# A change to a kernel

A Trainium2 kernel in raw Bass. Each change is traced through the code before it is run; then its result is given, and at the end why.

## The inputs

From the reference program:

~~~python
D_MODEL = 1024
BATCH = 1
SEQ = 256
DEPTH = 2
GRID_W = 64
N_Q_HEADS = 8
N_KV_HEADS = 2
HEAD_DIM = 64
Q_BLOCK = 128
ROPE_THETA = 10000.0
ATTN_WIDTH = N_Q_HEADS * HEAD_DIM
KV_WIDTH = N_KV_HEADS * HEAD_DIM
SGU_GROUPS = 8
SGU_WIDTH = 512
SGU_GROUP_DIM = SGU_WIDTH // SGU_GROUPS
SGU_CHUNK = 128
Q_END = ATTN_WIDTH
K_END = Q_END + KV_WIDTH
V_END = K_END + KV_WIDTH
Z_END = V_END + 2 * SGU_WIDTH
GA_END = Z_END + D_MODEL
IN_COLS = GA_END + D_MODEL
N_EXPERTS = 64
TOP_K = 8
N_GROUPS = 8
TOPK_GROUPS = 4
EXPERT_FF = 256
SHARED_FF = 256
ROUTED_SCALE = 2.5
MOE_BLOCK = 128
ALPHA = (2 * DEPTH) ** 0.25
BETA = (8 * DEPTH) ** -0.25
CTX_LEN = 256
N_MIXERS = 2
N_ATT = (DEPTH + 1) // 2
N_RWKV = DEPTH // 2
ATT_Q_HEADS = D_MODEL // HEAD_DIM
ATT_KV_HEADS = ATT_Q_HEADS // 4
ATT_GROUP = ATT_Q_HEADS // ATT_KV_HEADS
WINDOW = 128
BLOCK = 128
ROPE_BASE = 10000.0
RWKV_HEADS = D_MODEL // HEAD_DIM
DECAY_LORA = 64
ICLR_LORA = 64
GATE_LORA = 128
D_FF = 4 * D_MODEL
def setup_inputs(seed=0):
    out = dict(first_inputs(seed))
    for name, value in second_inputs(seed + 1).items():
        if name != "x":
            out[name + "_2"] = value
    return out
def setup_inputs(seed=0):
    import zlib
    import numpy as np
    out = dict(_drawn_inputs(seed))
    spreads = {}
    factors = {'q_scale': 8.0,
     'k_scale': 8.0,
     'sgu_ln_g': 8.0,
     'sgu_ln_b': 8.0,
     'b_spatial': 8.0,
     'w_branch_a': 2.785,
     'att_q_gain_2': 8.0,
     'att_k_gain_2': 8.0,
     'att_sink_2': 8.0,
     'rwkv_w1_2': 5.009,
     'rwkv_w2_2': 4.826,
     'rwkv_gn_g_2': 2.769,
     'rwkv_gn_b_2': 28.036}
    for name, (base, spread) in spreads.items():
        noise = np.random.default_rng([zlib.crc32(name.encode()), seed]).standard_normal(out[name].shape)
        drawn = base * np.exp(spread * noise) if base else spread * noise
        out[name] = jnp.asarray(drawn.astype(out[name].dtype))
    for name, factor in factors.items():
        out[name] = (out[name] * factor).astype(out[name].dtype)
    return out
~~~

## The kernel

This version passes the check below. Parts that the changes do not touch are left out, as marked.

~~~python
import math
from itertools import chain, groupby
from contextlib import ExitStack
import numpy as np
import concourse.bass as bass
from concourse import mybir
from concourse.alu_op_type import AluOpType as ALU
ACT = mybir.ActivationFunctionType
F32 = mybir.dt.float32
F32R = mybir.dt.float32r
AX = mybir.AxisListType.X
ALPHA = 4.0 ** 0.25
# ... lines 13 to 21 left out
NQ = NR // 2
# ... lines 23 to 45 left out
        self.sem, self.at, self.n = sem, at, 0
    def __call__(self, key=None, by=1):
# ... lines 48 to 57 left out
        self.tiles, self.of = tiles, {}
        self.restart()
    def restart(self):
        self.freed, self.turn, self.among = [() for _ in self.tiles], 0, range(8)
    def take(self, key, *freed):
        i = self.among[self.turn % len(self.among)]
        self.turn += 1
        return self.hold(i, key, *freed)
    def hold(self, i, key, *freed):
        old, self.freed[i], self.of[key] = self.freed[i], freed, self.tiles[i]
        return self.tiles[i], old
class Slots:
    def __init__(self, tiles, places, landed):
        self.places, self.tiles, self.landed, self.of, self.at = places, tiles, landed, {}, {}
        self.restart()
    def restart(self):
        self.used, self.turn, self.size = [() for _ in self.tiles], 0, NRING
    def take(self, key, used):
        i = self.turn % self.size
        self.turn = i + 1
        old, self.used[i], self.of[key], self.at[key] = self.used[i], used, self.tiles[i], self.places[i]
        return i, self.tiles[i], old
# ... lines 80 to 91 left out
    def act(self, out, in_, func, key=None, bias=0.0, scale=1.0, accum=None):
        more = {} if accum is None else {"accum_out": accum}
        self.e.wait_ge(*self.done.now())
        self.e.activation(out, in_, func, bias=bias, scale=scale, **more).then_inc(*self.done(key))
    def cp(self, out, in_, key=None):
        self.act(out, in_, ACT.Copy, key)
    def fma(self, out, in_, scale, bias, key=None):
        self.act(out, in_, ACT.Identity, key, bias=bias, scale=scale)
# ... lines 100 to 102 left out
    def tt(self, out, a, b, op, key=None):
        self.e.wait_ge(*self.done.now())
        self.e.tensor_tensor(out, a, b, op).then_inc(*self.done(key))
    def stt(self, out, a, s, b, op0, op1, key=None):
        self.e.wait_ge(*self.done.now())
        self.e.scalar_tensor_tensor(out, a, s, b, op0, op1).then_inc(*self.done(key))
    def ts(self, out, a, s1, s2, op0, op1, key=None):
# ... lines 110 to 112 left out
    def fma(self, out, in_, scale, bias, key=None):
        self.ts(out, in_, scale, bias, ALU.mult, ALU.add, key)
    def red(self, out, a, op, key=None):
        self.e.wait_ge(*self.done.now())
        self.e.tensor_reduce(out, a, AX, op).then_inc(*self.done(key))
    def rcp(self, out, a, key=None):
        self.e.wait_ge(*self.done.now())
        self.e.reciprocal(out, a).then_inc(*self.done(key))
    def cp(self, out, a, key=None):
        self.e.wait_ge(*self.done.now())
        self.e.tensor_copy(out, a).then_inc(*self.done(key))
    def ms(self, out, value, key=None):
        self.e.wait_ge(*self.done.now())
        self.e.memset(out, value).then_inc(*self.done(key))
    def top8(self, out, a, key=None):
        self.e.wait_ge(*self.done.now())
        self.e.max(out, a).then_inc(*self.done(key))
    def drop8(self, out, vals, a, imm, key=None):
        self.e.wait_ge(*self.done.now())
        self.e.match_replace(out, vals, a, imm).then_inc(*self.done(key))
    def bns(self, out, a, key=None):
        self.e.wait_ge(*self.done.now())
        self.e.bn_stats(out, a).then_inc(*self.done(key))
    def bna(self, out, a, key=None):
        self.e.wait_ge(*self.done.now())
        self.e.bn_aggr(out, a).then_inc(*self.done(key))
    def scan(self, out, a, b, key=None):
        self.e.wait_ge(*self.done.now())
        self.e.tensor_tensor_scan(out, a, b, 0.0, ALU.mult, ALU.add).then_inc(*self.done(key))
def bc(a, dim, n):
    dims = [list(d) for d in a.ap]
    dims.insert(dim, [0, n])
    return bass.AP(a.tensor, a.offset, dims)
# ... lines 146 to 148 left out
    ins = None
    for i, (a, b) in enumerate(pairs):
        ins = pe.matmul(out, a, b, start=start and i == 0, stop=stop and i == len(pairs) - 1)
    return ins
def program(nc, D, out):
    ctx = ExitStack()
    with ctx:
        def sb(name, n):
            return ctx.enter_context(nc.sbuf_tensor(name, [128, n], F32))
        at = Values()
# ... lines 159 to 165 left out
        XS = sb("XS", 2048)
        ident = sb("ident", 128)
        ones = sb("ones", 128)
        eps5 = sb("eps5", 1)
        eps6 = sb("eps6", 1)
# ... lines 171 to 182 left out
        psum = Banks([ctx.enter_context(nc.psum_tensor(f"ps{i}", [128, 512], F32)) for i in range(8)])
# ... lines 184 to 187 left out
        made = signal("pe_made")
# ... lines 189 to 198 left out
        VO = D["voff"]
        rw, rb, ltri, tri = (routing[:, i:j] for i, j in ((0, 512), (512, 576), (576, 640), (640, 832)))
        gate = [gates[:, 0:1024], gates[:, 1024:2048]]
        cr = condr[:, :].rearrange("p (k c) -> p k c", k=8)
        mv2 = mod2[:, :].rearrange("p (l v k s) -> p l v k s", l=2, v=6, k=8)
        XC = gates
        X = [XS[:, :].rearrange("p (k t) -> p k t", k=8), XC[:, :].rearrange("p (k t) -> p k t", k=8)]
# ... lines 206 to 209 left out
        def vec(name, n=8):
            o = VO[name]
            return vecs[:, o:o + n]
        def keep_warm(pe, b, n):
            for _ in range(n):
                pe.matmul(b[:, 0:256], ident[:, :], condr[:, 0:256], start=True, stop=True)
# ... lines 216 to 222 left out
        def load(sp, key, used, src, parts=None, also=()):
            i, tile, old = weights.take(key, [used, *also])
            for use in old:
                sp.wait_ge(*at[use])
            if i >= NRING + NAPART and weights.fresh is not None:
                ended(sp, weights.fresh, "pe", "act", "dve")
                weights.fresh = None
            dst = tile[:, 0:src.shape[1]] if parts is None else tile.rearrange("p (a b) -> p a b", a=parts)
            sp.dma_start(dst, src).then_inc(*weights.landed[i](key, 16))
        def freed(pe, old):
            for key in old:
                reach(pe, *at[key])
        def reach(pe, sem, n):
            if reached.get(sem, 0) < n:
                pe.wait_ge(sem, n)
                reached[sem] = n
        VECTORS = [(0, v) for v in range(6)] + [(1, v) for v in range(6)]
        FROM = (2, 8, 12)
# ... lines 241 to 981 left out
        ACC = 4
# ... lines 983 to 1002 left out
        def rounds(l):
            for p in range(-1, NR):
                Q = (p + 3) // 2 if p % 2 else (p + 2) // 2
# ... lines 1006 to 1012 left out
        def expert_rows(eng, name, l, e, first=FIRST):
# ... lines 1014 to 1037 left out
        def moe_pe(pe, l):
# ... lines 1039 to 1121 left out
            for p, new, Q, ks in rounds(l):
# ... lines 1123 to 1159 left out
                if p < 0:
                    places()
                    for i in range(4):
                        _, old = psum.hold(ACC + i, ("sum", l, i), ("sum out", l, i))
# ... lines 1164 to 1178 left out
                def block():
                    for e in range(64):
                        for t in range(2):
                            _, old = psum.hold((p % 2, 2)[t], ("over gu", l, e, t), ("over h", l, e, t))
# ... lines 1183 to 1210 left out
                if new == SHARE:
                    _, old = psum.hold(p % 2, ("shared up", l), ("shared h", l, 1))
# ... lines 1213 to 1308 left out
        def moe_dve(dve, l):
# ... lines 1310 to 1319 left out
            both = E.HX[:, 512:768].rearrange("p (g r c) -> p g r c", g=16, r=2)
            sums = E.HX[:, 0:512].rearrange("p (g d c) -> p g d c", g=16, d=4)
# ... lines 1322 to 1401 left out
            for p, new, Q, ks in rounds(l):
# ... lines 1403 to 1436 left out
                if new == SHARE:
                    dve.wait_ge(*at["shared a", l])
                    dve.wait_ge(*at["shared up", l])
# ... lines 1440 to 1443 left out
                    dve.wait_ge(*at["shared turned", l])
# ... lines 1445 to 1450 left out
            for nh in range(2):
                dve.wait_ge(*at["added", l, NR - 1, nh])
# ... lines 1453 to 1456 left out
            for t in range(2):
# ... lines 1458 to 1461 left out
                dve.wait_ge(*at["ln root", ("moe", l), t])
# ... lines 1463 to 1466 left out
        def norm_pe(pe, key, s, sq, *waits):
# ... lines 1468 to 1470 left out
            group(pe, b[:, 0:256], [(ones[:, :], sq[:, k, :]) for k in range(8)]).then_inc(*made((key, "squares", s)))
        def norm_act(act, do, key, l, which, s, sq, R, AB, dst_of, *waits):
# ... lines 1473 to 1478 left out
        def norm_root(act, do, key, s, R):
            act.wait_ge(*at[key, "squares", s])
            do.act(R, psum.of[key, "squares", s][:, 0:256], ACT.Sqrt, (key, "root", s), bias=eps6[:, 0:1],
                   scale=1.0 / 1024)
        def norm_scale(act, do, key, l, which, s, sq, AB, dst_of):
            ab = AB[:, s * 8:s * 8 + 8]
            act.wait_ge(*at[key, "scaled", s])
# ... lines 1486 to 1490 left out
        def norm_factor(dve, do, key, l, which, s, R, AB):
            ab = AB[:, s * 8:s * 8 + 8]
            do.stt(ab, mv2[:, l, 3 * which + 1, :, s], 1.0, vec(f"n{which + 1}g{l}"), ALU.add, ALU.mult)
            dve.wait_ge(*at[key, "root", s])
# ... lines 1495 to 1500 left out
        def eighths_act(act, do, key, l, which, streams, m, added):
            for k in range(8):
                act.wait_ge(*at[*added, k])
                if k == 0:
                    do.act(m.Rs[streams[0]][:, 0:1], eps6[:, 0:1], ACT.Sqrt)
                for s in streams:
                    do.act(m.sq[s][:, k, :], X[s][:, k, :], ACT.Square, (key, "squared", s, k))
            for s in streams:
                norm_root(act, do, key, s, m.Rs[s])
            for k in range(1, 8, 2):
                for s in streams:
                    act.wait_ge(*at[key, "scaled", s, k // 2])
                    do.fma(m.dst_of(s, k), m.sq[s][:, k, :], m.AB[:, s * 8 + k:s * 8 + k + 1],
                           mv2[:, l, 3 * which, k, s:s + 1], (key, "normed", s, k))
        def eighths_pe(pe, key, streams, m):
            banks = []
            for s in streams:
                b, old = psum.take((key, "squares", s), (key, "root", s))
                freed(pe, old)
                banks.append(b)
            for k in range(8):
                for s, b in zip(streams, banks):
                    reach(pe, *at[key, "squared", s, k])
                    ins = pe.matmul(b[:, 0:256], ones[:, :], m.sq[s][:, k, :], start=k == 0, stop=k == 7)
                    if k == 7:
                        ins.then_inc(*made((key, "squares", s)))
        def eighths_dve(dve, do, key, l, which, streams, m):
            for s in streams:
                norm_factor(dve, do, key, l, which, s, m.Rs[s], m.AB)
            for q in range(4):
                f = slice(2 * q, 2 * q + 2)
                for s in streams:
                    do.tt(m.sq[s][:, f, :], X[s][:, f, :], bc(m.Rs[s], 1, 2), ALU.mult, (key, "scaled", s, q))
                for s in streams:
                    k = 2 * q
                    do.fma(m.dst_of(s, k), m.sq[s][:, k, :], m.AB[:, s * 8 + k:s * 8 + k + 1],
                           mv2[:, l, 3 * which, k, s:s + 1], (key, "normed", s, k))
        def normed(eng, key, s):
            eng.wait_ge(*at[key, "normed", s, 6])
            eng.wait_ge(*at[key, "normed", s, 7])
# ... lines 1541 to 1547 left out
        PRODUCTS = (1, 2, 6, 7, 5, 3, 4)
        FREES = {1: "t1", 2: "c11", 3: "c12", 4: "c21", 5: "c22", 6: "u2", 7: "u3"}
        PAIRS = [[(s, j) for s in streams for j in range(16)] for streams in ((1, 0), (0,))]
        class MlpMemory:
            def __init__(self, nseg):
                self.n = nseg * 128
                if nseg == 2:
                    x, ring, tokens, ab, left, temps, ctx_, rs, raw1 = (
# ... lines 1556 to 1559 left out
                else:
                    tokens, sq, rs, ab, x, ring, left, temps, rows, spread, diag = (
# ... lines 1562 to 1580 left out
            def dst_of(self, s, k):
                j, e = k // 2, k % 2
                part = self.raw[j // self.per][:, e, :, j % self.per, :]
# ... lines 1584 to 1591 left out
            def half(self, kk, h):
                return self.h1[h][:, kk, :] if self.n == 256 else self.h1[0][:, kk, h * 128:h * 128 + 128]
        MLP = [MlpMemory(2), MlpMemory(1)]
# ... lines 1595 to 1599 left out
        def mlp_sp(sp, pump, l):
# ... lines 1601 to 1606 left out
            for m, (s, j) in enumerate(PAIRS[l]):
                load(sp, ("mlp2", l, m), out_done(l, m), D["mlp2"][l, j])
                if s:
                    later_sp(sp, 16 + m)
        def hidden_left(l, i, p, j):
            k = weights.of["mlp1", l, i].rearrange("p (j e c n) -> p j e c n", j=4, e=2, c=2)
# ... lines 1613 to 1626 stand in the diff
                    reach(pe, *at["sums", l, i, p])
# ... lines 1628 to 1635 stand in the diff
            s, j = PAIRS[l][n]
            m, w = MLP[l], weights.of["mlp2", l, n].rearrange("p (e h c) -> p e h c", e=2, h=2)
            h, ring = m.h1[s], m.ring[n % 2]
            left = [v[:, j % 2 * 128:j % 2 * 128 + 128] for v in m.left[n // 2 % 2]]
            t0, t1 = slice(0, 128), slice(128, 256)
            operands = {1: (h[:, 2 * j, t0], w[:, 0, 0, :]), 2: (h[:, 2 * j + 1, t0], w[:, 1, 0, :]), 3: (left[2], w[:, 1, 1, :]),
# ... lines 1642 to 1645 left out
            for p, seat in zip(PRODUCTS, seats):
                if j == 0:
                    _, old = psum.hold(seat, ("p", l, "out", s, p), (FREES[p], l, "out", s))
# ... lines 1649 to 1670 left out
        def rows_pe(pe, n):
# ... lines 1672 to 1674 left out
            for i in range(4):
# ... lines 1676 to 1679 left out
                else:
                    t, h = divmod(n - 2, 2)
                    ins = pe.transpose(b[:, o], X[0][:, 4 * h + i, t * 128:t * 128 + 128], ident[:, :])
            ins.then_inc(*made(("rows", n)))
        def mlp_pe(pe, pump, l, nseg):
# ... lines 1685 to 1693 stand in the diff
            psum.among = ((psum.turn + 7) % 8,)
            for n, (s, j) in enumerate(PAIRS[l]):
# ... lines 1696 to 1699 left out
                if l == 0 and n == 21:
                    eighths_pe(pe, ("scan", 1), [1], R)
                if l and 1 <= n < 7:
                    rows_pe(pe, n - 1)
                out_pe(pe, l, n, seats)
            psum.turn, psum.among = psum.among[0], range(8)
# ... lines 1706 to 1712 stand in the diff
                    h = h[:, 2 * i:2 * i + 2, :]
                    do.act(h, h, ACT.Relu)
                    do.act(h, h, ACT.Square, ("squared", l, i) if k == nseg - 1 else None)
            def first_term(key, t1):
# ... lines 1717 to 1737 left out
        def combined_dve(dve, do, key, t1, u, c11, c12, c21, c22):
# ... lines 1739 to 1742 left out
            dve.wait_ge(*at["t1", *key])
# ... lines 1744 to 1762 left out
        def mlp_pool(pool, l, before):
            do = VectorSteps(pool, filled)
            pool.wait_ge(*at[*before])
            for i in range(16):
                sums_pool(pool, do, l, i)
        def right_dve(dve, do, l, n):
            w = weights.of["mlp2", l, n].rearrange("p (e h c) -> p e h c", e=2, h=2)
            t1, t2, t4 = MLP[l].ring[n % 2]
# ... lines 1771 to 1776 left out
        def left_dve(dve, do, l, q):
# ... lines 1778 to 1780 left out
            dve.wait_ge(*at["squared", l, j + 1])
# ... lines 1782 to 1787 left out
        def tokens_dve(dve, do, l, nseg):
            m = MLP[l]
            for s in range(nseg):
                dve.wait_ge(*at[("mlp", l), "normed", s, 7])
            parts = [(r, *(t[q] for t in m.tokens)) for q, r in enumerate(m.raw)]
            for r, t1, t2, t4 in parts:
                do.tt(t1, r[:, 0, 1], r[:, 0, 0], ALU.subtract)
            for r, t1, t2, t4 in parts:
                do.tt(t2, r[:, 1, 1], t1, ALU.subtract, ("tokens", l, 6) if r is m.raw[-1] else None)
            for r, t1, t2, t4 in parts:
                do.tt(r[:, 0, 1], r[:, 1, 1], r[:, 0, 1], ALU.subtract, ("tokens", l, 7) if r is m.raw[-1] else None)
            for r, t1, t2, t4 in parts:
                do.tt(t4, t2, r[:, 1, 0], ALU.subtract, ("tokens", l, 4) if r is m.raw[-1] else None)
            if at.counting:
                at.known["tokens", l, 5] = at["tokens", l, 6]
        def back_dve(dve, do, s, q):
            dve.wait_ge(*at["back", s, q])
            for kk in range(2):
                k = 2 * q + kk
                x = X[s][:, k, :]
                do.stt(x, psum.of["back", s, q][:, kk * 256:kk * 256 + 256], mv2[:, 0, 5, k, s:s + 1], x, ALU.mult, ALU.add,
                       ("mlp added", 0, s, k))
        def mlp_dve(dve, pump, l, nseg, before):
            do, m, pairs = VectorSteps(dve, formed), MLP[l], PAIRS[l]
# ... lines 1812 to 1819 stand in the diff
                    right_dve(dve, do, l, i - 14)
                if i == 14:
# ... lines 1822 to 1871 left out
        class AttentionMemory:
            def first(self, h):
# ... lines 1874 to 1926 left out
        def turning_pe(pe, s, src, warm=0):
# ... lines 1928 to 1940 left out
        def attention_pe(pe, pump):
# ... lines 1942 to 1949 left out
            ins.then_inc(*made(("qkv", "squares", 1)))
# ... lines 1951 to 2001 left out
        def attention_act(act):
# ... lines 2003 to 2009 left out
            for k in range(1, 8, 2):
                act.wait_ge(*at["qkv", "scaled", 1, k // 2])
# ... lines 2012 to 2017 left out
            for i, t in BLOCKS:
# ... lines 2019 to 2023 left out
                if i != 5:
                    act.wait_ge(*at["head sums", i, t])
# ... lines 2026 to 2032 left out
        def attention_dve(dve, pump):
# ... lines 2034 to 2055 left out
            for i, t in BLOCKS:
# ... lines 2057 to 2060 left out
                dve.wait_ge(*at["qkv squares", i, t])
# ... lines 2062 to 2070 left out
                dve.wait_ge(*at["head root", i, t])
# ... lines 2072 to 2079 left out
            def context_added(i, x):
                if (i, x) in OUT_AT:
# ... lines 2082 to 2084 left out
                    do.stt(x, psum.of["attended", mt, 1][:, 0:256], mv2[:, 0, 2, mt, 1:2], x, ALU.mult, ALU.add,
                           ("attention added", mt, "context"))
            attend_dve(dve, pump, b_heads(), context_added)
            for mt in range(8):
                dve.wait_ge(*at["attended", mt, 0])
                add_gated(do, 0, 0, mt, psum.of["attended", mt, 0], 1, ("attention added", mt))
# ... lines 2091 to 2096 stand in the diff
                    0, *[2048] * 7, 512, 512, 1088, 128, 8)
                self.base = 7 * 2048 + 1024 + 1088 + 128 + 8
                self.r, self.k, self.kk, self.b = (v8(a) for a in (r, k_, kk, b_))
# ... lines 2100 to 2125 left out
            def read(self, r, ks):
                d, t0, t1 = READS[r]
                return self.Y[d][:, ks, t0:t1]
# ... lines 2129 to 2132 left out
        R = ScanMemory()
# ... lines 2134 to 2150 left out
        SB = [ScanBuffers(d) for d in range(2)]
# ... lines 2152 to 2203 left out
        def features_pe(pe, s):
# ... lines 2205 to 2241 left out
            ins.then_inc(*made(("kk sums", s)))
# ... lines 2243 to 2245 left out
            if s == 0:
                for d in range(2):
# ... lines 2248 to 2252 left out
                    group(pe, b[:, 0:256], [(w[:, k, :], R.xg[:, k, :]) for k in range(8)]).then_inc(*made(("gate low", d)))
                for d in range(2):
# ... lines 2255 to 2257 left out
                    for q in range(4):
# ... lines 2259 to 2264 left out
                        ins.then_inc(*made(("gate up", d, q)))
# ... lines 2266 to 2268 left out
        def spread_pe(pe, key, rows, ready, warm=0):
            for j in range(4):
                _, old = psum.take((key, "spread", j), (key, "spread out", j))
# ... lines 2272 to 2280 left out
        def spread_dve(dve, do, key, dst, done=None):
# ... lines 2282 to 2327 left out
        def decays_act(act, s, d, j, c):
            do, m, sums = ScalarSteps(act, acted), SB[d], R.sg[d][:, :, c * 64:c * 64 + 64]
# ... lines 2330 to 2356 left out
        def mix(do, s, m, dst, ks=range(8)):
# ... lines 2358 to 2420 left out
        def in_turn(s, first, second, beside=()):
# ... lines 2422 to 2435 left out
        def steps(s, d):
            order = list(chunks(d))
# ... lines 2438 to 2447 left out
        def seat(a, o):
# ... lines 2449 to 2453 left out
        def scan_pe(pe, s, d):
# ... lines 2455 to 2490 left out
            def read(y, G, away):
                for a, o in each_head():
                    k, i = seat(a, o)
                    r = other(k) if away else k
                    yield pe.matmul(y[a // 4][o, a % 4, :], m.VU[a // 4][r, i, :], G[r, i, 1, :],
                                    start=not away and a % 4 == 0, stop=away and a % 4 == 3)
# ... lines 2497 to 2506 left out
            def to_state(dz):
                for a, o in each_head():
                    _, i = seat(a, o)
# ... lines 2510 to 2633 left out
        def scan_act(act, s, d):
# ... lines 2635 to 2642 left out
            def shifted_bonus(q):
                act.wait_ge(*at["bonus", "out", q])
                for k in (2 * q, 2 * q + 1):
                    do.act(R.bonus[:, k, :], R.bonus[:, k, :], ACT.Identity, ("bonus shifted", q) if k % 2 else None,
                           bias=vec("gn_b")[:, k:k + 1])
            for j, c, _, after in steps(s, d):
# ... lines 2649 to 2659 left out
                for lev in range(1, 5):
                    if (s, d, j) == (0, 0, 2):
                        act.wait_ge(*at["rk", lev])
                        for k in (2 * lev - 2, 2 * lev - 1):
                            do.act(R.bonus[:, k, :], R.bonus[:, k, :], ACT.Copy, ("bonus part", lev) if k % 2 else None,
                                   scale=vec("r_k")[:, k:k + 1])
# ... lines 2666 to 2699 left out
        def scan_dve(dve, s, d):
# ... lines 2701 to 2703 left out
            def from_the_end(c):
                sums = R.sg[d][:, :, c * 64:c * 64 + 64]
                do.tt(m.Ep[:, :, 1:65], bc(sums[:, :, 63], 2, 64), sums, ALU.subtract)
                do.cp(m.Ep[:, :, 0], sums[:, :, 63], ("from the end", s, d, c))
            def scaled(j, c):
# ... lines 2709 to 2720 left out
            for j, c, z, after in steps(s, d):
# ... lines 2722 to 2752 left out
                for lev in range(1, 5):
# ... lines 2754 to 2758 left out
                    if (s, d, j) == (0, 0, 3):
                        q = lev - 1
                        dve.wait_ge(*at["wide out", 0, 2, 3])
                        dve.wait_ge(*at["bonus", q])
# ... lines 2763 to 2784 left out
        def scan_pool(pool, s, d):
            do, m = VectorSteps(pool, filled), SB[d]
            def grown(j, c):
# ... lines 2788 to 2790 left out
                elif d == 0 and s == 0:
                    pool.wait_ge(*at["gate low", 1])
# ... lines 2793 to 2798 left out
            for j, c, z, after in steps(s, d):
# ... lines 2800 to 2810 left out
                for lev in range(1, 5):
# ... lines 2812 to 2816 left out
                    if (s, d, j) == (0, 0, 1):
                        pool.wait_ge(*at["gate low", 1])
                        do.tt(R.bonus[:, 2 * lev - 2:2 * lev, :], R.rec[:, 2 * lev - 2:2 * lev, :], R.k[:, 2 * lev - 2:2 * lev, :],
                              ALU.mult, ("rk", lev))
                    if (s, d, j) == (0, 0, 3):
                        f = slice(2 * lev - 2, 2 * lev)
                        for e in range(2):
                            pool.wait_ge(*at["gate up out", e, 3])
# ... lines 2825 to 2828 left out
                for q in range(2):
                    if (s, d, j) == (0, 0, 3):
                        for i in (2 * q, 2 * q + 1):
                            f = slice(2 * i, 2 * i + 2)
                            pool.wait_ge(*at["bonus shifted", i])
# ... lines 2834 to 2861 left out
        def ahead_act(act):
            do, ab = ScalarSteps(act, acted), R.AB[:, 0:8]
            act.wait_ge(*at["mlp added", 0, 0, 7])
# ... lines 2865 to 2871 left out
            for k in range(1, 8, 2):
                act.wait_ge(*at[AHEAD, "scaled", 0, k // 2])
# ... lines 2874 to 2882 left out
        def ahead_dve(dve):
# ... lines 2884 to 2887 left out
            dve.wait_ge(*at[AHEAD, "root", 0])
# ... lines 2889 to 2898 left out
            for q in range(4):
                f = slice(2 * q, 2 * q + 2)
                dve.wait_ge(*at[AHEAD, "normed", 0, 2 * q + 1])
# ... lines 2902 to 2910 left out
            for k in range(8):
                do.stt(R.mix0[:, k, :], xx[:, k, :], vec("mu0")[:, k:k + 1], h[:, k, :], ALU.mult, ALU.add, ("mix", 0, 0, k))
                yield
        def per_bank(r):
            return 8 if r == 2 else 2
# ... lines 2916 to 2928 stand in the diff
                ins.then_inc(*made(("mean", r, q)))
        def centred_dve(dve, do, r, qs):
            w = per_bank(r)
            for q in qs:
                y = R.read(r, slice(w * q, w * q + w))
                dve.wait_ge(*at["mean", r, q])
                do.stt(y, banked(r, psum.of["mean", r, q], w), -1.0 / 64, y, ALU.mult, ALU.add, ("centred", r, q))
        def squares_act(act, do, r, qs):
            w = per_bank(r)
            for q in qs:
# ... lines 2939 to 2946 stand in the diff
                    reach(pe, *at["square", r, k // per_bank(r)])
                ins = head_sum(pe, b, k, R.tq[r])
            ins.then_inc(*made(("var sums", r)))
        def root_act(act, do, r):
            act.wait_ge(*at["var sums", r])
            do.act(R.var[r], banked(r, psum.of["var sums", r], 1)[:, 0, :], ACT.Sqrt, ("var root", r), bias=epsg[:, 0:1],
                   scale=1.0 / 64)
# ... lines 2954 to 2962 stand in the diff
            for h in range(2):
                for j in range(4):
                    ins = pe.matmul(banked(r, psum.of["factors", r, j], 2)[:, h, :], R.gained[h][32 * j:32 * j + 32, :],
# ... lines 2966 to 2981 stand in the diff
            for h in range(2):
                mean_pe(pe, 0, (2 * h, 2 * h + 1))
                yield
# ... lines 2985 to 2993 stand in the diff
            do.act(R.var[0][:, 0:1], epsg[:, 0:1], ACT.Sqrt)
            yield
# ... lines 2996 to 3003 left out
        def read_dve(dve):
            do = VectorSteps(dve, formed)
            centred_dve(dve, do, 1, range(4))
            yield
# ... lines 3008 to 3056 stand in the diff
            sp.wait_ge(*at["decays summed", 0, 1])
            sp.dma_start(scanm[:, 0:256], D["gained_heads"]).then_inc(*tables["gained"]("gained", 16))
            for i in range(4):
# ... lines 3060 to 3066 stand in the diff
            for s in (1, 0):
                features_pe(pe, s)
                ways = [chain(scan_pe(pe, s, 0), read_pe(pe)) if s == 0 else with_ahead(scan_pe(pe, s, 0), ahead_pe(pe)),
# ... lines 3070 to 3087 stand in the diff
                features_act(act, s, before)
                ways = [chain(scan_act(act, s, 0), read_act(act)) if s == 0 else with_ahead(scan_act(act, s, 0), ahead_act(act)),
                        scan_act(act, s, 1)]
                in_turn(s, *ways, between(chain(idle(1 - s), values_act(act, s)), ways[1], 5))
# ... lines 3092 to 3097 stand in the diff
            for s, before in ((1, ("mlp", 0)), (0, ("scan", 1))):
                features_dve(dve, s, before)
                ways = [chain(scan_dve(dve, s, 0), read_dve(dve)) if s == 0 else with_ahead(scan_dve(dve, s, 0), ahead_dve(dve)),
# ... lines 3101 to 3117 stand in the diff
            sp.dma_start(cond[:, :], D["cond"]).then_inc(*tables["cond"]("cond", 16))
            pump = sp_pump(sp)
            for l in range(2):
# ... lines 3121 to 3170 left out
        def pool(gp):
            gp.memset(ident[:, :], 0.0).then_inc(*filled("zeros"))
            gp.wait_ge(*at["zeros"])
            gp.affine_select(out=ident[:, :], in_=ident[:, :], compare_op=ALU.not_equal, fill=1.0, base=0,
                             pattern=[[-1, 128]], channel_multiplier=1).then_inc(*filled("ident"))
            gp.dma_start(ltri, D["ltri"].partition_broadcast(128)).then_inc(*tables["ltri"]("ltri", 16))
            gp.dma_start(tri, D["tri"]).then_inc(*tables["tri"]("tri", 16))
            gp.wait_ge(*at["mod piece", 4 * FROM[0] - 1])
# ... lines 3179 to 3181 left out
            moe_pool(gp, 0)
            gate_bias(gp, 1, 2)
            mixer_pool(gp, 1)
            gate_bias(gp, 1, 5)
            moe_pool(gp, 1)
# ... lines 3187 to 3193 stand in the diff
        for engine in (sync, tensor, scalar, vector, pool):
            engine(rehearsal)
        at.counting = False
# ... lines 3197 to 3216 left out
def both(a, f):
    return np.stack([f(a[l]) for l in range(a.shape[0])])
def layout(I):
    I = {k: np.asarray(v) for k, v in I.items()}
# ... lines 3221 to 3278 left out
    order = np.zeros((128, 353), np.float32)
    later = sorted(range(len(FIRST), 64), key=lambda e: (-CAPS[e], e))
    order[:, list(range(len(FIRST))) + later] = np.arange(64)
    bias = 63.0 - np.arange(64)
    bias[list(FIRST)] = 2.0 ** 20 * (len(FIRST) - np.arange(len(FIRST)))
# ... lines 3284 to 3298 left out
def layout2(I):
    A = {}
    first = cols_i(I["ada_w_2"][0])[0:20]
# ... lines 3302 to 3339 left out
    def half(m_):
# ... lines 3341 to 3354 left out
    D, given = {}, {}
    for name, a in arrays.items():
        D[name] = nc.dram_tensor("in_" + name, a.shape, F32, kind="ExternalInput").ap()
# ... lines 3358 to 3363 left out
~~~

## The check

Each version is built for the chip and then run in the instruction-level simulator with its race detector on. The run must end, and the outputs must be finite and agree with the reference within bounds. A version can fail by a data race, a semaphore race, a deadlock, NaN or inf, wrong values, a read of memory that it has not written, or a refusal by the build. The simulator fills memory that was never written with NaN and refuses most reads of bytes that still belong to an earlier tile.

## Change 1, to the kernel above

~~~diff
--- before.py
+++ after.py
@@ -1613,14 +1613,10 @@
             if p in (3, 5, 6):
                 return MLP[l].ring[i % 2][{5: 0, 6: 1, 3: 2}[p]][:, j * 128:j * 128 + 128]
             return k[:, j, {1: 0, 2: 1, 4: 1, 7: 0}[p], {1: 0, 2: 0, 4: 1, 7: 1}[p], :]
-        def hidden_pe(pe, l, i):
+        def hidden_pe(pe, l, i, products=PRODUCTS):
             m = MLP[l]
-            if i == 0:
-                b, old = psum.take(("mlp warm", l))
-                freed(pe, old)
-                keep_warm(pe, b, (12, 6)[l])
             reach(pe, *at["mlp1", l, i])
-            for p in PRODUCTS if i else (1, 2, 3, 6, 7, 5, 4):
+            for p in products:
                 b, old = psum.take(("p", l, i, p), (FREES[p], l, i))
                 freed(pe, old)
                 if p in (6, 7, 5, 3):
@@ -1628,8 +1624,10 @@
                 if i == 0 and p in (6, 7, 5, 4):
                     reach(pe, *at["tokens", l, p])
                 for j in range(4):
-                    if i == 0 and p in (1, 2, 3):
+                    if i == 0 and l == 0 and p in (1, 2, 3):
                         reach(pe, *at[("mlp", l), "normed", m.n // 256 if p == 3 else 0, 2 * j + (p != 1)])
+                    if i == 0 and l == 1 and p in (1, 2, 3):
+                        reach(pe, *at["half normed", int(p != 3), 2 * j + (p != 1)])
                     ins = pe.matmul(b[:, 0:m.n], hidden_left(l, i, p, j), m.moving(p, j), start=j == 0, stop=j == 3)
                 ins.then_inc(*made(("p", l, i, p)))
         def out_pe(pe, l, n, seats):
@@ -1685,9 +1683,17 @@
             m = MLP[l]
             if l == 0:
                 pump.until(1, 0, 3, 4)
-            eighths_pe(pe, ("mlp", l), range(nseg), m)
+            if l == 0:
+                eighths_pe(pe, ("mlp", l), range(nseg), m)
+                b, old = psum.take(("mlp warm", l))
+                freed(pe, old)
+                keep_warm(pe, b, 12)
+                hidden_pe(pe, l, 0, (1, 2, 3, 6, 7, 5, 4))
+            else:
+                hidden_pe(pe, l, 0, (1, 2, 6, 5, 4))
             for i in range(16):
-                hidden_pe(pe, l, i)
+                if i:
+                    hidden_pe(pe, l, i)
                 if l == 0:
                     later_mods_pe(pe, i)
             seats = [(psum.turn + i) % 8 for i in range(7)]
@@ -1706,7 +1712,8 @@
             end(("mlp", l), "pe", made)
         def mlp_act(act, l, nseg, before):
             do, m = ScalarSteps(act, acted), MLP[l]
-            eighths_act(act, do, ("mlp", l), l, 1, range(nseg), m, (before + " added",))
+            if l == 0:
+                eighths_act(act, do, ("mlp", l), l, 1, range(nseg), m, (before + " added",))
             def squares(i):
                 act.wait_ge(*at["c21", l, i])
                 for k, h in enumerate(m.h1):
@@ -1812,8 +1819,9 @@
             ended(dve, before, "pe", "act")
             if l == 0:
                 pump.until(1, 0, 3, 4)
-            eighths_dve(dve, do, ("mlp", l), l, 1, range(nseg), m)
-            tokens_dve(dve, do, l, nseg)
+            if l == 0:
+                eighths_dve(dve, do, ("mlp", l), l, 1, range(nseg), m)
+                tokens_dve(dve, do, l, nseg)
             for i in range(16):
                 combined_dve(dve, do, (l, i), m.t1[i % 2], m.u, *(m.half(2 * i + e, h) for e in range(2) for h in range(2)))
                 if i > 13:
@@ -2091,6 +2099,7 @@
             end("attention", "dve", formed)
         READS = (0, 0, 256), (1, 64, 256), (1, 0, 64)
         READ_AT = 3, 1, 0
+        PARTS = slice(128, 256), slice(0, 128)
         class ScanMemory:
             def __init__(self):
                 r, k_, kk, b_, sg0, sg1, vT, z0, z1, self.cs, self.bo, self.kvec = carve(
@@ -2916,13 +2925,11 @@
         def banked(r, b, w):
             n = READS[r][2] - READS[r][1]
             return b[:, 0:w * n].rearrange("p (k t) -> p k t", k=w)
-        def bank_at(seat, key, *freed_by):
-            return psum.take(key, *freed_by) if seat is None else psum.hold((psum.turn + seat) % 8, key, *freed_by)
-        def mean_pe(pe, r, qs, seat=None):
+        def mean_pe(pe, r, qs):
             w = per_bank(r)
             reach(pe, *at["y out", 0, READS[r][0], READ_AT[r], 1])
             for q in qs:
-                b, old = bank_at(seat, ("mean", r, q), ("centred", r, q))
+                b, old = psum.take(("mean", r, q), ("centred", r, q))
                 freed(pe, old)
                 for c in range(w):
                     ins = pe.matmul(banked(r, b, w)[:, c, :], R.bo, R.read(r, w * q + c), start=True, stop=True)
@@ -2939,8 +2946,8 @@
                 f = slice(w * q, w * q + w)
                 act.wait_ge(*at["centred", r, q])
                 do.act(R.tq[r][:, f, :], R.read(r, f), ACT.Square, ("square", r, q))
-        def variance_pe(pe, r, seat=None):
-            b, old = bank_at(seat, ("var sums", r), ("var root", r))
+        def variance_pe(pe, r):
+            b, old = psum.take(("var sums", r), ("var root", r))
             freed(pe, old)
             for k in range(8):
                 if k % per_bank(r) == 0:
@@ -2954,9 +2961,9 @@
         def inverse_dve(dve, do, r):
             dve.wait_ge(*at["var root", r])
             do.rcp(R.var[r], R.var[r], ("var inverse", r))
-        def factors_pe(pe, r, seat=None):
+        def factors_pe(pe, r):
             for j in range(4):
-                _, old = bank_at(None if seat is None else seat + j, ("factors", r, j), ("factored", r, j))
+                _, old = psum.take(("factors", r, j), ("factored", r, j))
                 freed(pe, old)
             reach(pe, *at["gained"])
             reach(pe, *at["var inverse", r])
@@ -2966,16 +2973,13 @@
                                     R.var[r][32 * j:32 * j + 32, :], start=True, stop=True)
                     if h:
                         ins.then_inc(*made(("factors", r, j)))
-        def scaled_dve(dve, do, r):
+        def scaled_dve(dve, do, r, t, key):
+            d, t0, t1 = READS[r]
             for j in range(4):
-                y = R.read(r, slice(j, 8, 4))
+                y = R.Y[d][:, j:8:4, t]
                 dve.wait_ge(*at["factors", r, j])
-                do.tt(y, y, banked(r, psum.of["factors", r, j], 2), ALU.mult, ("factored", r, j))
-        def gated_dve(do, r):
-            d, t0, t1 = READS[r]
-            y = R.read(r, slice(0, 8))
-            do.tt(y, y, R.G[d][:, :, t0:t1], ALU.mult, ("gate used", r))
-            do.tt(y, y, R.shared[:, :, t0:t1], ALU.add)
+                f = banked(r, psum.of["factors", r, j], 2)[:, :, t.start - t0:t.stop - t0]
+                do.tt(y, y, f, ALU.mult, (key, r, j))
         def read_pe(pe):
             mean_pe(pe, 1, range(4))
             yield
@@ -2985,9 +2989,14 @@
             for r in (1, 0):
                 variance_pe(pe, r)
                 yield
-            for r in (1, 0):
-                factors_pe(pe, r)
-                yield
+            factors_pe(pe, 1)
+            yield
+            b, old = psum.take(("read warm",))
+            freed(pe, old)
+            keep_warm(pe, b, 4)
+            yield
+            factors_pe(pe, 0)
+            yield
         def read_act(act):
             do = ScalarSteps(act, acted)
             act.wait_ge(*at["mean", 1, 0])
@@ -3008,49 +3017,114 @@
             for h in range(2):
                 centred_dve(dve, do, 0, (2 * h, 2 * h + 1))
                 yield
+            gated_dve(dve, do, 1)
             yield
-            for r in (1, 0):
-                inverse_dve(dve, do, r)
-                yield
+            inverse_dve(dve, do, 1)
+            yield
+            yield
+            inverse_dve(dve, do, 0)
+            scaled_dve(dve, do, 1, slice(64, 256), "factored")
+            yield
             for i in range(4):
                 dve.wait_ge(*at["gated bonus", i])
-            scaled_dve(dve, do, 1)
+            y = R.Y[1][:, :, PARTS[0]]
+            do.tt(y, y, R.shared[:, :, PARTS[0]], ALU.add)
+            for q in range(4):
+                dve.wait_ge(*at["gated half", q])
+            scaled_dve(dve, do, 0, PARTS[0], "first factored")
+            both_dve(do, 0)
             yield
-            scaled_dve(dve, do, 0)
-            gated_dve(do, 1)
-            yield
+        def gated_dve(dve, do, r):
+            w, y = per_bank(r), R.read(r, slice(0, 8))
+            d, t0, t1 = READS[r]
+            for q in range(8 // w):
+                dve.wait_ge(*at["square", r, q])
+            do.tt(y, y, R.G[d][:, :, t0:t1], ALU.mult, ("gate used", r))
         def gated_pool(pool):
             do = VectorSteps(pool, filled)
+            for q in range(4):
+                f = slice(2 * q, 2 * q + 2)
+                pool.wait_ge(*at["square", 0, q])
+                do.tt(R.Y[0][:, f, :], R.Y[0][:, f, :], R.G[0][:, f, :], ALU.mult, ("gated half", q))
+            for j in range(4):
+                f, t = slice(j, 8, 4), PARTS[1]
+                pool.wait_ge(*at["factored", 0, j])
+                do.tt(R.Y[0][:, f, t], R.Y[0][:, f, t], R.shared[:, f, t], ALU.add, ("bonus added", j))
+        def both_dve(do, part):
+            t = PARTS[part]
             for j in range(4):
                 f = slice(j, 8, 4)
-                pool.wait_ge(*at["factored", 0, j])
-                do.tt(R.Y[0][:, f, :], R.Y[0][:, f, :], R.G[0][:, f, :], ALU.mult, ("gated half", j))
-        def output_pe(pe, mt, part, ks):
+                do.tt(R.Y[0][:, f, t], R.Y[0][:, f, t], R.Y[1][:, f, t], ALU.add, ("both", part, j))
+        def output_pe(pe, part, mt):
             i, c = mt // 2, mt % 2
-            t = (slice(64, 256), slice(0, 64))[part]
             w = weights.of["rw_o", i].rearrange("p (k c) -> p k c", k=8)
             reach(pe, *at["rw_o", i])
-            if part:
-                b = psum.of["read out", i]
-                reach(pe, *at["read out begun", 2 * i + 1])
-            elif c == 0:
-                b, old = bank_at((6, 7, 0, 1)[i], ("read out", i), ("read out added", 2 * i + 1))
+            if c == 0:
+                _, old = psum.take(("read out", part, i), ("read out added", part, 2 * i + 1))
                 freed(pe, old)
-            else:
-                b = psum.of["read out", i]
-            for n, k in enumerate(ks):
-                reach(pe, *at["both", part, 0 if part else k % 4])
-                ins = pe.matmul(b[:, c * 256 + t.start:c * 256 + t.stop], w[:, k, c * 128:c * 128 + 128], R.Y[0][:, k, t],
+            b = psum.of["read out", part, i]
+            for n, k in enumerate((0, 4, 1, 5, 2, 6, 3, 7)):
+                reach(pe, *at["both", part, k % 4])
+                ins = pe.matmul(b[:, c * 128:c * 128 + 128], w[:, k, c * 128:c * 128 + 128], R.Y[0][:, k, PARTS[part]],
                                 start=n == 0, stop=n == 7)
-            ins.then_inc(*made(("read out", mt) if part else ("read out half", mt)))
-        def both_dve(do, part, ks, t, key):
-            do.tt(R.Y[0][:, ks, t], R.Y[0][:, ks, t], R.Y[1][:, ks, t], ALU.add, ("both", part, key))
-        def output_added(dve, do, mt, part):
-            t = (slice(64, 256), slice(0, 64))[part]
-            x, o = X[0][:, mt, t], mt % 2 * 256
-            dve.wait_ge(*at["read out" if part else "read out half", mt // 2 * 2 + 1])
-            do.stt(x, psum.of["read out", mt // 2][:, o + t.start:o + t.stop], mv2[:, 1, 2, mt, 0:1], x, ALU.mult, ALU.add,
-                   ("read out added" if part else "read out begun", mt))
+            if c:
+                ins.then_inc(*made(("read out", part, i)))
+        def output_dve(dve, do, part, i):
+            dve.wait_ge(*at["read out", part, i])
+            for c in range(2):
+                mt = 2 * i + c
+                x = X[0][:, mt, PARTS[part]]
+                do.stt(x, psum.of["read out", part, i][:, c * 128:c * 128 + 128], mv2[:, 1, 2, mt, 0:1], x, ALU.mult, ALU.add,
+                       ("read out added", part, mt))
+        class HalfNorm:
+            m = MLP[1]
+            def dst(self, part, k):
+                j, e = k // 2, k % 2
+                return self.m.raw[j // self.m.per][:, e, 1 - part, j % self.m.per, :]
+            def square_act(self, act, do, part, i):
+                f, t = slice(2 * i, 2 * i + 2), PARTS[part]
+                act.wait_ge(*at["read out added", part, 2 * i + 1])
+                do.act(self.m.sq[0][:, f, t], X[0][:, f, t], ACT.Square, ("half squared", part, i))
+            def squares_pe(self, pe, part):
+                b, old = psum.take(("half squares", part), ("half root", part))
+                freed(pe, old)
+                for k in range(8):
+                    reach(pe, *at["half squared", part, k // 2])
+                    ins = pe.matmul(b[:, 0:128], ones[:, :], self.m.sq[0][:, k, PARTS[part]], start=k == 0, stop=k == 7)
+                ins.then_inc(*made(("half squares", part)))
+            def root_act(self, act, do, part):
+                act.wait_ge(*at["half squares", part])
+                do.act(self.m.Rs[0][:, PARTS[part]], psum.of["half squares", part][:, 0:128], ACT.Sqrt, ("half root", part),
+                       bias=eps6[:, 0:1], scale=1.0 / 1024)
+            def factor_dve(self, do):
+                do.stt(self.m.AB[:, 0:8], mv2[:, 1, 4, :, 0], 1.0, vec("n2g1"), ALU.add, ALU.mult)
+            def scaled_dve(self, dve, do, part):
+                m, t = self.m, PARTS[part]
+                dve.wait_ge(*at["half root", part])
+                do.rcp(m.Rs[0][:, t], m.Rs[0][:, t])
+                for q in range(4):
+                    f, k = slice(2 * q, 2 * q + 2), 2 * q
+                    do.tt(m.sq[0][:, f, t], X[0][:, f, t], bc(m.Rs[0][:, t], 1, 2), ALU.mult, ("half scaled", part, q))
+                    do.fma(self.dst(part, k), m.sq[0][:, k, t], m.AB[:, k:k + 1], mv2[:, 1, 3, k, 0:1], ("half normed", part, k))
+            def scaled_act(self, act, do, part):
+                m = self.m
+                for q in range(4):
+                    k = 2 * q + 1
+                    act.wait_ge(*at["half scaled", part, q])
+                    do.fma(self.dst(part, k), m.sq[0][:, k, PARTS[part]], m.AB[:, k:k + 1], mv2[:, 1, 3, k, 0:1],
+                           ("half normed", part, k))
+            def later_tokens_dve(self, dve, do):
+                dve.wait_ge(*at["half normed", 0, 7])
+                r = self.m.raw[0]
+                do.tt(r[:, 0, 1], r[:, 1, 1], r[:, 0, 1], ALU.subtract, ("tokens", 1, 7))
+            def tokens_dve(self, dve, do):
+                dve.wait_ge(*at["half normed", 1, 7])
+                r, (t1, t2, t4) = self.m.raw[0], (t[0] for t in self.m.tokens)
+                do.tt(t2, r[:, 0, 1], r[:, 0, 0], ALU.add, ("tokens", 1, 6))
+                do.tt(t1, r[:, 1, 1], t2, ALU.subtract, ("tokens", 1, 5))
+                do.tt(t4, t2, r[:, 1, 0], ALU.subtract, ("tokens", 1, 4))
+        HALF = HalfNorm()
+        EARLY = 7, 3
         def rwkv_sp(sp):
             features_sp(sp, 1)
             features_sp(sp, 0)
@@ -3060,7 +3134,7 @@
                 if i == 3:
                     weights.size, weights.turn = 4, 3
                     weights.used[3] = [("ar", 0, 1, 0), ("rk", 4)]
-                load(sp, ("rw_o", i), ("read out", 2 * i + 1), D["rw_o"][i])
+                load(sp, ("rw_o", i), ("read out", 1, i), D["rw_o"][i])
             weights.size, weights.turn = NRING, 4
             weights.used[4] = [("gate used", 2)]
         def rwkv_pe(pe):
@@ -3070,18 +3144,24 @@
                         scan_pe(pe, s, 1)]
                 in_turn(s, *ways, chain(idle(1 - s), wide_pe(pe, s, 2, R.mixed[3])))
                 end(("scan", s), "pe", made)
-            order = 0, 4, 1, 5, 2, 6, 3, 7
-            mean_pe(pe, 2, [0], 0)
-            output_pe(pe, 0, 0, order)
-            variance_pe(pe, 2, 1)
-            output_pe(pe, 1, 0, order)
-            factors_pe(pe, 2, 2)
-            for mt in range(2, 8):
-                output_pe(pe, mt, 0, order)
+            mean_pe(pe, 2, [0])
+            output_pe(pe, 0, 0)
+            output_pe(pe, 0, 1)
+            variance_pe(pe, 2)
+            output_pe(pe, 0, 2)
+            factors_pe(pe, 2)
+            for mt in range(3, 8):
+                output_pe(pe, 0, mt)
             for mt in range(8):
-                output_pe(pe, mt, 1, order)
-            psum.turn += 2
+                if mt == 2:
+                    HALF.squares_pe(pe, 0)
+                output_pe(pe, 1, mt)
             end("read out", "pe", made)
+            hidden_pe(pe, 1, 0, EARLY)
+            HALF.squares_pe(pe, 1)
+            b, old = psum.take(("mlp warm", 1))
+            freed(pe, old)
+            keep_warm(pe, b, 8)
         def rwkv_act(act):
             do = ScalarSteps(act, acted)
             for s, before in ((1, ("mlp", 0)), (0, ("scan", 1))):
@@ -3092,6 +3172,15 @@
                 end(("scan", s), "act", acted)
             squares_act(act, do, 2, [0])
             root_act(act, do, 2)
+            for i in range(4):
+                HALF.square_act(act, do, 0, i)
+            HALF.square_act(act, do, 1, 0)
+            HALF.root_act(act, do, 0)
+            HALF.scaled_act(act, do, 0)
+            for i in range(1, 4):
+                HALF.square_act(act, do, 1, i)
+            HALF.root_act(act, do, 1)
+            HALF.scaled_act(act, do, 1)
             end("read out", "act", acted)
         def rwkv_dve(dve):
             do = VectorSteps(dve, formed)
@@ -3101,17 +3190,24 @@
                         scan_dve(dve, s, 1)]
                 in_turn(s, *ways, chain(decays_dve(dve, s, 1), opening(ways[1], 3)))
                 end(("scan", s), "dve", formed)
+            centred_dve(dve, do, 2, [0])
+            scaled_dve(dve, do, 0, PARTS[1], "factored")
+            gated_dve(dve, do, 2)
+            inverse_dve(dve, do, 2)
+            scaled_dve(dve, do, 2, slice(0, 64), "factored")
             for j in range(4):
-                dve.wait_ge(*at["gated half", j])
-                both_dve(do, 0, slice(j, 8, 4), slice(64, 256), j)
-            centred_dve(dve, do, 2, [0])
-            inverse_dve(dve, do, 2)
-            scaled_dve(dve, do, 2)
-            gated_dve(do, 2)
-            both_dve(do, 1, slice(0, 8), slice(0, 64), 0)
-            for part in range(2):
-                for mt in range(8):
-                    output_added(dve, do, mt, part)
+                dve.wait_ge(*at["bonus added", j])
+            both_dve(do, 1)
+            HALF.factor_dve(do)
+            for i in range(4):
+                output_dve(dve, do, 0, i)
+            output_dve(dve, do, 1, 0)
+            HALF.scaled_dve(dve, do, 0)
+            HALF.later_tokens_dve(dve, do)
+            for i in range(1, 4):
+                output_dve(dve, do, 1, i)
+            HALF.scaled_dve(dve, do, 1)
+            HALF.tokens_dve(dve, do)
             end("read out", "dve", formed)
         def sync(sp):
             sp.dma_start(vecs[:, :], D["vecs"]).then_inc(*tables["vecs"]("vecs", 16))
@@ -3187,7 +3283,7 @@
             attention_pool(gp)
             mlp_pool(gp, 0, ("attended", 1, 0))
             rwkv_pool(gp)
-            mlp_pool(gp, 1, ("read out half", 1))
+            mlp_pool(gp, 1, ("read out", 0, 0))
             rows_pool(gp)
         rehearsal = Rehearsal()
         weights.fresh = None
~~~

### Trace

1. Inventory, in diff order.
- `hidden_pe` takes `products`. Its warm-up moves out, and for `l == 1` it waits on "half normed".
- `mlp_pe`, `mlp_act`, `mlp_dve` run the eighths norm only for `l == 0`. PE takes (1,2,6,5,4) for layer 1, unit 0.
- `PARTS` = columns 128:256, then 0:128.
- `bank_at` is gone. `mean_pe`, `variance_pe`, `factors_pe` always use `psum.take`.
- `scaled_dve` takes a column range and key. `gated_dve` gates before scaling.
- `read_pe` gains a warm bank, and `read_dve` is reordered.
- `gated_pool` gates after squares, then adds `shared` on 0:128.
- `output_pe`, `output_dve` work by part. `HalfNorm` is new, as is `EARLY = 7, 3`.
- `rwkv_pe/act/dve` are resequenced, and in `rwkv_sp` the `rw_o` loads take a new key, ("read out", 1, i). `mlp_pool` now waits on ("read out", 0, 0).

2. Is the gated sum still the same value? Before: Y0·f0·G0 + Y1·f1·G1 + shared, with shared added to Y1. Now Y1 is multiplied by G in `gated_dve`, then by factors. Columns 128:256 get `shared` in Y1 and columns 0:128 get it in Y0 ("bonus added"). Each column gets it once. Read 1 covers 64:256 and read 2 covers 0:64, so Y1 is fully scaled. Factor slices: r=0 gives 128:256 then 0:128, r=1 gives 0:192, r=2 gives 0:64. All are inside the banked view.

3. Does early gating spoil the variance? `gated_dve` waits on every `at["square", r, q]`, and `gated_pool` on `at["square", 0, q]` for the same two k rows it multiplies. Squares are copied to `R.tq` first, and `variance_pe` reads only that. Square follows centred, which follows mean, so PE's mean reads are over too.

4. Order of Y0 writers. Pool writes "gated half" q = 0..3. DVE waits on all four, then scales PARTS[0] and adds Y1. After the scan DVE scales PARTS[1] under "factored", pool waits `at["factored", 0, j]` and adds, and DVE waits "bonus added" j = 0..3 before `both_dve(do, 1)`. PE waits "both", part, k % 4. Each cross-engine edge has a named wait; same-engine vector steps wait on `done.now()`. Pool touches only SBUF here.

5. Could DVE's new wait on "gated half" inside `read_dve` deadlock? `gated_pool` has no yield, so it runs whole where `rwkv_pool` calls it. That call and `in_turn` are left out. A cycle needs pool scan work ahead of it that depends on DVE work issued after the last read segment. The printed lines cannot show one; DVE's segment count stays 8, with this wait in the last. This remains an open risk.

6. Banks after the scan, numbering the first take B0. mean 2 is B0, out(0,0) B1, var B2, out(0,1) B3, factors B4–B7, out(0,2) B0 (freed by centred 2), out(0,3) B1 (freed by "read out added",0,1), out(1,0) B2, half squares 0 B3, outs (1,1..3) B4–B6, p7 B7, p3 B0, half squares 1 B1, warm B2. Each freeing key must be issued by DVE or ACT without needing the waiting PE instruction. out(0,3) needs output_dve(0,0), which needs factors 2 and "bonus added"; PE issued factors 2 earlier. Half squares 0 needs squares 0..3, and DVE issues all four part 0 additions first. out(1,1) needs factored 2,0, which is earlier. No cycle among these.

7. Before them: factors 0 now frees its banks only after `centred_dve(2)`, which waits on mean 2. If four or more scan takes fell between factors 0 and mean 2, mean 2 or a scan take would wait on factored 0. The scan's takes are left out. factors 0 sits in PE's last read segment, leaving few steps behind it; not decided by printed lines.

8. ACT against DVE in the tail. ACT: squares (0,0..3), (1,0), root 0, scaled 0, squares (1,1..3), root 1, scaled 1. DVE: outs (0,0..3), (1,0), scaled 0, later tokens, outs (1,1..3), scaled 1, tokens. Square (1,0) waits on an addition DVE issues before its wait for root 0. Scaled 0 on ACT waits "half scaled", issued before DVE's `at["half normed", 0, 7]`. PE's squares 0 come before out(1,1), whose additions come later. The interleave runs.

9. Strassen operands. `dst` stores part p at half 1−p, so part 0 (128:256) is half 1. Product 3 waits part 0, k = 2j+1, in line with the odd half-1 operand. Products 1 and 2 wait part 1, with k = 2j and 2j+1. Tokens: r01' = r11 − r01; t2 = r01' + r00 = r11 − r01 + r00; t1 = r11 − t2 = r01 − r00; t4 = t2 − r10. These are the four old values. r01 is overwritten under key 7 and never needed raw afterwards: t1 is rebuilt from r11. The even rows are DVE's own, and the odd rows are covered by the 7th key of each part.

10. Products split. p7 and p3 run early; then 1→B3, 2→B4, 6→B5, 5→B6, 4→B7. B7 holds p7, so p4 waits "u3". u3 combines u2 with p7, needing p1, p6 and p7, all already issued; c21 takes p4 after u3. Unit 1's p1 takes B0, waiting "c12", whose p5 and p3 are issued. Not circular. The body of `combined_dve` is partly unseen, but PRODUCTS order puts 4 last.

11. EARLY needs `mlp1,1,0` and sums 3 from pool. Slot 4 frees on ("gate used", 2). "gated half" was waited on before that key, so G[0] is covered too. The pool's sums wait on PE's out(0,0), issued long before. The rest of `mlp_sp` is unseen.

12. Memory overlap of MLP[1] with scan memory. Old ACT wrote `sq` after the first `read out added` while PE still read Y0, so `sq` tolerated Y0. The new first square follows `both_dve(1)`, with Y1, G and var dead. `raw` and `AB` used to be written after `ended(dve, before, "pe", "act")`; now `HALF.scaled_dve(0)` writes raw while PE reads Y0 for part 1. The carve offsets are left out. Likewise pool's sums may start before `variance_pe(2)` reads tq. Nothing printed puts these in the same bytes.

13. PSUM flags: every new matmul chain has start at n == 0 or k == 0. In "read out", the c=0 and c=1 groups are sequential in a bank with disjoint columns, so, by the Trainium skill's PSUM page, clearing bits leaves finished data intact.

14. Weighing. Values, key order and bank rotation close. The remaining risks are the early `raw` write over a possible Y0 alias (race), and a wait cycle around "gated half" or "factored",0. The riskiest new access whose ordering is printed is pool's add on Y0, closed by `pool.wait_ge(*at["factored", 0, j])`. The forecast is that the version passes, with a race or deadlock as the alternative.

Verdict before the run: it passes the check (chance of passing: 66 in 100).

### Result

The version passed the check. It also gave the right result on a Trainium2 chip.

## Why change 1 passed

A near version failed with a data race:

~~~text
PsumBankConflict: PSUM bank conflict (core 0): PE WRITE(ps7) and the earlier Activation READ(ps7) both use PSUM bank 7, partitions 0-31, and nothing orders them: the earlier instruction is Activation instruction #1136 and engine PE is only synchronized with Activation instructions through #1135.
Prior Instruction I-40263 : ACT Activation wait:S[act_did]>=1135 out=[dt.float32@arena_set+18632:[[45384, 128], [1, 256]]] in=[dt.float32@ps7_set:[[512, 128], [1, 256]], dt.float32@epsg_set:[[1, 128], [1, 1]], 0.015625, 0] func=ActivationFunctionType.Sqrt  update:S[act_did]++1
[cut]
~~~

From that version to this one:

~~~diff
--- before.py
+++ after.py
@@ -2992,5 +2992,7 @@
             factors_pe(pe, 1)
             yield
-            keep_warm(pe, psum.of["var sums", 0], 4)
+            b, old = psum.take(("read warm",))
+            freed(pe, old)
+            keep_warm(pe, b, 4)
             yield
             factors_pe(pe, 0)
@@ -3022,5 +3024,5 @@
             yield
             inverse_dve(dve, do, 0)
-            scaled_dve(dve, do, 1, PARTS[0], "first factored")
+            scaled_dve(dve, do, 1, slice(64, 256), "factored")
             yield
             for i in range(4):
@@ -3190,5 +3192,4 @@
                 end(("scan", s), "dve", formed)
             centred_dve(dve, do, 2, [0])
-            scaled_dve(dve, do, 1, slice(64, 128), "factored")
             scaled_dve(dve, do, 0, PARTS[1], "factored")
             gated_dve(dve, do, 2)
~~~

The easy place to break is the new warm-up inside `read_pe`, between `factors_pe(pe, 1)` and `factors_pe(pe, 0)`. The near version wrote it into `psum.of["var sums", 0]`, the bank that `root_act` reads with `ACT.Sqrt`. Its message names a PE write to ps7 against Activation instruction #1136, a Sqrt over 256 columns with `epsg` and scale 0.015625. `READS[0]` spans 256 columns, which makes it the root of read 0.

Of the two inverses, PE had waited only for `at["var inverse", 1]`. The wait on `at["var inverse", 0]` came only later, in `factors_pe(pe, 0)`.

This version uses `b, old = psum.take(("read warm",))` and `freed(pe, old)`. The take gets the next bank in rotation, and `freed` waits for whatever its last holder declared. In the code, `("var root", 0)` is the key that guards the var sums bank. The other two hunks regroup DVE's scaling of read 1 and so release the banks of `factors_pe(pe, 1)` earlier; they change neither the Sqrt nor the target of the warm-up, and the message does not concern them. The deciding rule comes from the message and the Trainium skill's PSUM page: two engines must not touch one bank and quadrant unordered, and the hardware does not arbitrate. The version also gave the right result on the chip; the near version on a chip is not run.

The trace in hindsight. The forecast was right. Step 11 is incomplete: by the printed `if p in (6, 7, 5, 3)` and the `reach` on `at["sums", l, i, p]`, the early products wait for sums 7 as well as sums 3. The trace never tested the read warm-up: step 1 only listed "`read_pe` gains a warm bank", and step 6 began its rotation after the scan, so the place where the near version failed was not closed. Steps 2 to 4 and 9 did close the values and the new Pool and DVE edges. Steps 5, 7, 10, 11 and 12 leaned on left-out code: the `in_turn` schedule, the scan's takes, the body of `combined_dve`, the rest of `mlp_sp` and the carve offsets. The passing run settles those doubts for this version: no wait cycle around "gated half" or "factored", and no reported race from the early `raw` write.

To carry over. When a change adds filler matmuls such as `keep_warm`, treat them as PSUM writes: find the last reader of the chosen bank on another engine, and the wait on PE that covers that very read rather than its sibling.
